# A change to a kernel

A Trainium2 kernel in raw Bass. Each change is traced through the code before it is run; then its result is given, and at the end why.

## The inputs

From the reference program:

~~~python
D_MODEL = 1024
BATCH = 1
SEQ = 512
DEPTH = 1
HEAD_DIM = 64
A_HEADS = 8
A_KV_HEADS = 2
A_WINDOW = 128
B_HEADS = 8
B_KV_GROUPS = 2
CMP_BLOCK = 32
CMP_STRIDE = 16
CMP_HIDDEN = 256
SLC_BLOCK = 64
SLC_TOPK = 16
NSA_WINDOW = 512
NUM_BUCKETS = 32
MAX_DISTANCE = 128
D_FF = 2816
CONV_WIDTH = 3
Q_BLOCK = 128
EPS = 1e-6
NEG = -1e30
BIG = 1e30
A_Q_DIM = A_HEADS * HEAD_DIM
A_KV_DIM = A_KV_HEADS * HEAD_DIM
B_Q_DIM = B_HEADS * HEAD_DIM
B_KV_DIM = B_KV_GROUPS * HEAD_DIM
B_GATE_DIM = 3 * B_HEADS
IN_SPLITS = (A_Q_DIM, A_KV_DIM, A_KV_DIM, B_Q_DIM, B_KV_DIM, B_KV_DIM, B_KV_DIM, B_KV_DIM, B_KV_DIM, B_KV_DIM, B_GATE_DIM, D_MODEL, D_MODEL)
IN_DIM = sum(IN_SPLITS)
IN_OFFSETS = tuple(int(o) for o in np.cumsum(IN_SPLITS)[:-1])
MEM_TOKENS = 256
ROPE_THETA = 10000.0
RMS_EPS = 1e-6
NEG_INF = -1e30
MLA_HEADS = 8
Q_LORA = 256
KV_LORA = 128
MLA_NOPE = 64
MLA_ROPE = 32
MLA_QK = MLA_NOPE + MLA_ROPE
MLA_V = 64
MLA_W = MLA_HEADS * MLA_V
DIFF_HEADS = 4
DIFF_D = 32
def setup_inputs(seed=0):
    out = dict(first_inputs(seed))
    for name, value in second_inputs(seed + 1).items():
        if name != "x":
            out[name + "_2"] = value
    return out
def setup_inputs(seed=0):
    import zlib
    import numpy as np
    out = dict(_drawn_inputs(seed))
    spreads = {}
    factors = {'norm_mix': 8.0,
     'attn_sinks': 8.0,
     'cmp_pos_k': 8.0,
     'norm_ffn': 3.42,
     'conv_b': 6.588,
     'norm_g_2': 8.0,
     'mla_q_norm_g_2': 8.0,
     'mla_kv_norm_g_2': 8.0,
     'mla_qn_g_2': 8.0,
     'mla_kn_g_2': 8.0,
     'diff_qn_g_2': 8.0,
     'diff_kn_g_2': 8.0,
     'diff_lambda_2': 3.683,
     'diff_subln_g_2': 8.0,
     'mem_norm_g_2': 8.0,
     'mem_qn_g_2': 8.0,
     'mem_kn_g_2': 8.0}
    for name, (base, spread) in spreads.items():
        noise = np.random.default_rng([zlib.crc32(name.encode()), seed]).standard_normal(out[name].shape)
        drawn = base * np.exp(spread * noise) if base else spread * noise
        out[name] = __import__('jax').numpy.asarray(drawn.astype(out[name].dtype))
    for name, factor in factors.items():
        out[name] = (out[name] * factor).astype(out[name].dtype)
    return out
~~~

## The kernel

This version passes the check below. Parts that the changes do not touch are left out, as marked.

~~~python
import math
import numpy as np
import concourse.bass as bass
from concourse import mybir
F = mybir.dt.float32
R = mybir.dt.float32r
I32 = mybir.dt.int32
ALU = mybir.AluOpType
ACT = mybir.ActivationFunctionType
AX = mybir.AxisListType
P = 128
SEQ = 512
# ... lines 13 to 23 left out
EPS = 1e-6
# ... lines 25 to 65 left out
class Chain:
    def __init__(self, eng, sem):
        self.eng, self.sem, self.n = eng, sem, 0
    def link(self, ins):
        self.n += 1
        ins.then_inc(self.sem, 1)
        self.eng.wait_ge(self.sem, self.n)
def build(nc, t, out):
    from contextlib import ExitStack
    ctx = ExitStack()
    with ctx:
        def sb(name, shape, dt=F):
            return ctx.enter_context(nc.sbuf_tensor(name, shape, dt))
        def sem(name):
            return ctx.enter_context(nc.semaphore(name))
# ... lines 81 to 84 left out
        with nc.sbuf_tensor("FX", [P, 8, SEQ], F) as FX:
            pass
        FXR = sb("FXR", [P, 8, SEQ], R)
        r_keep = nc.dram_tensor("r_keep", [P, SEQ], F, kind="Internal").ap()
# ... lines 89 to 101 left out
        PB = sb("PB", [P, 7 * SEQ])
# ... lines 103 to 105 left out
        BONE = sb("BONE", [P, P])
# ... lines 107 to 114 left out
        SS = sb("SS", [P, 64])
# ... lines 116 to 119 left out
        PS = ctx.enter_context(nc.psum_tensor("PS", [P, 8, SEQ], F))
# ... lines 121 to 129 left out
        YT, YSQ = PB[:, 5 * SEQ:6 * SEQ], PB[:, 6 * SEQ:7 * SEQ]
        W2 = YT.rearrange("p (w h n) -> p w h n", w=2, h=2)
        def hi(tile):
            return BHI[:, tile, :] if tile < 24 else HHI[:, tile - 24, :] if tile < 32 else XR[:, 2 * (tile - 32), :]
        def lo(tile):
            return BLO[:, tile, :] if tile < 24 else HLO[:, tile - 24, :] if tile < 32 else XR[:, 2 * (tile - 32) + 1, :]
# ... lines 136 to 144 left out
        def col(name, j=0):
            return CL[:, COL[name] + j:COL[name] + j + 1]
# ... lines 147 to 162 left out
        r_fin, r_out, r_in = sem("r_fin"), sem("r_out"), sem("r_in")
# ... lines 164 to 183 left out
        y_out, stored = sem("y_out"), sem("stored")
        stacked = [sem(f"stacked{h}") for h in range(4)]
        paired = [sem(f"paired{h}") for h in range(4)]
        diag = sem("diag")
        x_fin, x_out, x_in, m_tok = sem("x_fin"), sem("x_out"), sem("x_in"), sem("m_tok")
# ... lines 189 to 198 stand in the diff
                        place=CAUSAL["place"] + [(2, 256 + 32 * q_) for q_ in range(4)], groups=[[1, 4, 5, 6, 7], [0, 2], [3]])
        WINDOW = dict(spans=[(0, 128), (0, 256), (128, 256), (256, 256)],
                      place=[(0, 0), (0, 128), (1, 0), (1, 256)], groups=[[0, 1], [2, 3]])
        MEMORY = dict(spans=[(0, 256)] * 4, place=[(0, 0), (0, 256), (1, 0), (1, 256)], groups=[[0, 1], [2, 3]])
# ... lines 203 to 213 left out
        def turned_slot(name, m):
            if name != "ab":
                return GROUP[name][1][m["n"] % 2]
            return PT_AB[m["i"] % 2] if m["i"] else 18
# ... lines 218 to 225 left out
        def halves(m):
            own = m["rows"].start
# ... lines 228 to 232 left out
        ab = []
        heads = [(0, r, g) for r in range(4) for g in range(2)] + [(1, r, g) for r in range(4) for g in range(2)]
        for y, (blk, r, g) in enumerate(heads):
            rows = slice(g * DH, g * DH + DH)
            base = dict(qs=part(g, 4 * blk + r), y=y, rows=rows, ytile=4 * blk + r, bank=6 + y % 2, bias=y, h=4 * g + r, scale=DH ** -0.5)
            if blk == 0:
                ab.append(dict(base, kind="bias", ks=[part(w, K_AT[8][g]) for w in (0, 1)], v=vtok(0, g),
                               nkb=4, kb=window_kb, b0=[128, 0, 0, 0], sink=True, first=True, last=True, **WINDOW))
            else:
                for b, tile in ((1, 9), (2, 10)):
                    ab.append(dict(base, kind="bias", ks=[part(w, K_AT[tile][g]) for w in (0, 1)],
                                   v=vtok(b, g), nkb=4, kb=causal_kb,
                                   b0=[384 - 128 * q_ for q_ in range(4)], gate=12 * g + 3 * r + b,
                                   first=b == 1, last=b == 2, **(WITH_CMP if b == 1 else CAUSAL)))
                ab[-2].update(cmp=12 * g + 3 * r, kcs=[part(w, 22)[:, KC + 32 * g:KC + 32 * g + 32] for w in (0, 1)])
        DQ, DK, DV, MQ, MK, MV, Y_DM, Y_MEM, PT_DM, CQ, CKV = 20, 8, 10, 12, 22, 23, 20, 12, (0, 1280), (16, 15), 14
# ... lines 249 to 251 left out
        dm = []
        for h in range(4):
            for m in range(2):
                dv = whole(DV, 2).rearrange("p (t n) -> p t n", t=NT)
                dm.append(dict(kind="bias", h=h, stack=STACK[h][2 * m:2 * m + 2],
                               v=lambda kb, h=h, dv=dv: dv[:, kb, (h // 2) * P:(h // 2 + 1) * P],
                               nkb=4, kb=causal_kb, b0=[384 - 128 * q_ for q_ in range(4)], scale=32 ** -0.5,
                               y=h, rows=slice(64 * (h % 2), 64 * (h % 2) + 64), ytile=Y_DM + h // 2, ztile=4 + h // 2,
                               bank=6 + h % 2, first=m == 1, last=m == 1, mode=("hold", "sub")[m], diff=True, **CAUSAL))
        for h in range(4):
            rows = slice(64 * (h % 2), 64 * (h % 2) + 64)
            mv = whole(MV).rearrange("p (t n) -> p t n", t=2)
            dm.append(dict(kind="bias", b0=[0, 0, 0, 0], h=h, pair=(lo(24 + h), lo(28 + h)),
                           v=lambda kb, h=h, mv=mv: mv[:, kb, (h // 2) * P:(h // 2 + 1) * P],
                           nkb=2, kb=lambda kb: (0, SEQ), scale=64 ** -0.5, y=4 + h, rows=rows,
                           ytile=Y_MEM + h // 2, ztile=6 + h // 2, bank=6 + h % 2, first=True, last=True, **MEMORY))
        mla = []
        for h in range(NH):
            mla.append(dict(kind="bias", q=[part(w, LQ + h)[0:96] for w in (0, 1)],
                            k=[part(w, LK[h])[0:96] for w in (0, 1)],
                            v=lambda kb, h=h: whole(LV[kb])[:, (h // 2) * P:(h // 2 + 1) * P],
                            nkb=4, kb=causal_kb, b0=[384 - 128 * q_ for q_ in range(4)], scale=96 ** -0.5,
# ... lines 274 to 281 stand in the diff
            for i, m in enumerate(maps):
                m["g0"], m["t0"] = ng, nt
                m["s_free"], m["t_free"] = [], []
                for g, qs in enumerate(m["groups"]):
                    b = m["place"][qs[0]][0]
                    m["s_free"].append(s_bank.get(b))
# ... lines 288 to 293 left out
                m["g1"], m["t1"] = ng, nt
                m["n0"] = m["t0"] if maps is ab else m["t0"] - len([n for n in maps[:i] if "latent" in n or "pair" in n])
                m["i"], m["prev"] = i, maps[i - 1]
                m["slot"] = i % 3 if maps is LATE else (i + 2) % 3 if i >= 9 else i % 2
                m["held"] = [n for n in maps[:i] if n["slot"] == m["slot"]][-1:]
                m["prev2"] = max([n["t1"] for n in maps[:i] if n["slot"] == m["slot"]], default=0)
# ... lines 300 to 306 stand in the diff
                    m["p"].append(at)
                    at += nk
        for m in LATE:
            m["pack"] = True
        GROUP = {"ab": (ab, PT_AB), "late": (LATE, PT_DM)}
        def diff_tile(maps, i):
            if 0 <= i < len(maps) and maps[i].get("diff") and maps[i]["last"] and maps[i]["h"] % 2:
                return maps[i]["h"] // 2
# ... lines 315 to 321 stand in the diff
            if m["slot"] == 2:
                return X[:, 4:8, :].rearrange("p a b -> p (a b)")[:, 0:1280]
# ... lines 324 to 351 left out
        def late(g, tiles, kpart, bank, tb):
# ... lines 353 to 364 left out
        SQUARES_OF = [n for n, h in enumerate(HEADS) if not h["mla"]]
# ... lines 366 to 400 left out
        def turned_block(m, pt, kb):
            q0, q1 = m["kb"](kb)
            if "pack" not in m:
                return BF[:, pt + kb, :]
            at = pt + packed(m, kb, q0 // P)
            return PACK[:, at:at + q1 - q0]
# ... lines 407 to 419 left out
        def _(sp):
# ... lines 421 to 424 left out
            sp.dma_start(RW[:, :], bass.AP(t["rows"].tensor, 0, [[0, P], [1, NROW]])).then_inc(ld_small, 16)
# ... lines 426 to 469 left out
            def stack_heads():
                sp.wait_ge(unit_used, UNIT["wout2"] - 1)
                for h in range(1, 4):
                    if h == 3:
                        sp.wait_ge(unit_used, UNIT["wout2"])
                        sp.wait_ge(ATT["late"]["scores"], mla[2]["g1"])
                    for m in range(2):
                        stack_part(h, m)
            def pair_heads():
                sp.wait_ge(h_lo, 8)
                sp.wait_ge(ATT["late"]["scores"], dm[3]["g1"])
                for h in range(4):
                    rows = slice(64 * (h % 2), 64 * (h % 2) + 64)
                    for w in range(2):
                        sp.dma_start(lo(24 + h)[64 * w:64 * w + 64, :].bitcast(F), part(w, MQ + h // 2)[rows, :].bitcast(F)).then_inc(paired[h], 16)
                sp.wait_ge(ATT["late"]["scores"], dm[5]["g1"])
# ... lines 486 to 506 left out
        def _(pool):
# ... lines 508 to 517 left out
            pool.memset(BONE[0:64, 0:64], 1.0).then_inc(consts, 1)
            pool.wait_ge(consts, 3)
            pool.memset(BONE[64:128, 64:128], 1.0).then_inc(consts, 1)
# ... lines 521 to 534 left out
            def widest(m):
                pool.wait_ge(ATT["late"]["normed"], m["n0"] + 1)
# ... lines 537 to 557 left out
                if h % 2:
                    low_halves(at, at + 1)
                    at += 1
# ... lines 561 to 566 stand in the diff
                    if m["i"] < 2:
                        low_halves(UNIT["wout2"] + m["i"], UNIT["wout2"] + m["i"] + 1)
                elif m.get("mode") == "hold":
# ... lines 570 to 574 left out
                elif "pair" in m:
                    pool.wait_ge(ATT["late"]["normed"], m["n0"] + 1)
                    for q in m["groups"][1]:
# ... lines 578 to 583 stand in the diff
            chain = Chain(act, act_step)
            def stream(c, n=0, i=0):
                if isinstance(c, int) and n == 0 and c >= NPOS:
# ... lines 587 to 590 left out
                act.activation(WHI[:, c % 2, :], RAW[:, c % 2, :], ACT.Copy).then_inc(split_hi, 1)
            def used(c, n=0, i=0):
                act.wait_ge(unit_used, (c + 1) + n * i)
            def norm_tile(k, i, s, done=None):
# ... lines 595 to 601 left out
                act.activation(tile_at(HHI, i, s), x, ACT.Copy, scale=gain_at(NORM_GAIN[k], i, s)).then_inc(n_hi, 1)
                for m in range(per):
                    act.activation(SQ[(n + m) % 2], x, ACT.Square, scale=gain_at("g_final", i, s) if m else 1.0).then_inc(n_sq, 1)
# ... lines 605 to 614 left out
            for kt in range(KT):
                if kt % 2 == 0:
                    act.wait_ge(ld_x[kt // 2], 16)
                act.activation(HHI[:, kt, :], X[:, kt, :], ACT.Copy, scale=col("g_mix", kt)).then_inc(n_hi, 1)
            stream(1)
            for kt in range(KT):
# ... lines 621 to 629 left out
                act.activation(SQ[kt % 2], X[:, kt, :], ACT.Square).then_inc(n_sq, 1)
# ... lines 631 to 638 left out
            for c in range(13):
                if c != 1:
                    stream(u + (c + 3 if c else 4))
                if c < 11:
                    act.wait_ge(scaled, c + 1)
                    ps = PS[:, c % 4, :]
                    if c < 8:
                        act.activation(hi(c)[0:64, :], ps[0:64, :], ACT.Copy)
                        act.activation(lo(c)[64:128, :], ps[64:128, :], ACT.Copy).then_inc(proj_hi, 1)
# ... lines 648 to 670 left out
            for tk in range(NT):
                act.activation(V_TOK[:, tk, :], PS[:, 4 + tk, 0:384], ACT.Copy, scale=RT[:, tk:tk + 1]).then_inc(v_hi, 1)
# ... lines 673 to 682 left out
            act.activation(FX[0:64, 6, :], PS[64:128, 2, :], ACT.Copy).then_inc(cmp_half, 1)
            act.wait_ge(cmp_sum, 1)
            act.activation(FX[0:64, 6, :], FX[0:64, 7, :], ACT.Gelu_apprx_tanh).then_inc(gelu_done, 1)
            def attention(name):
# ... lines 687 to 700 stand in the diff
                        pt = turned_slot(name, m)
                        for g, qs in enumerate(m["groups"]):
                            act.wait_ge(A["turned"], m["t0"] + g + 1)
                            for q in [q for q in qs if q <= 4]:
                                for to, src in turned_aps(m, pt, q):
                                    ins = act.activation(to, src, ACT.Copy)
                            ins.then_inc(A["p_hi"], 1)
                    if name == "ab" and i == 1:
                        act.wait_ge(gelu_t, 1)
                        act.activation(FX[:, 7, 0:256], PS[:, 2, 0:256], ACT.Copy).then_inc(gelu_copied, 1)
# ... lines 711 to 717 left out
                    if name == "ab" and i == LATE_K:
                        act.wait_ge(A["scores"], ab[8]["g0"])
# ... lines 720 to 723 left out
                    if i + 1 < len(maps):
                        m = maps[i + 1]
                        for g, qs in enumerate(m["groups"]):
                            act.wait_ge(A["biased"], m["g0"] + g + 1)
# ... lines 728 to 738 left out
                        if name == "late" and i == 0:
                            stream(UNIT["wout2"])
                            tanh_gate(5)
                            for tk in range(NT):
# ... lines 743 to 746 left out
                                act.activation(whole(LV[tk]), PS[:, (4, 5, 6, 7)[tk], :], ACT.Copy).then_inc(vm_hi, 1)
                        if name == "late" and i == 1:
                            stream(UNIT["wout2"] + 1)
                        if name == "late" and i == mla[6]["i"]:
                            act.wait_ge(A["scores"], maps[i]["g0"])
                            act.dma_start(X[:, 0:4, :], x_keep[:, 0:4, :]).then_inc(x_in, 16)
# ... lines 753 to 764 stand in the diff
                        act.wait_ge(A["pv"], m["n"])
                        for half, qs in halves(m):
                            ins = act.activation(blocks_of(yt[rows, :], qs), blocks_of(PS[half:half + DH, m["bank"], :], qs), ACT.Copy)
                        ins.then_inc(A["y_hi"], 1)
                    if name == "ab":
                        for u in fills(i - 1):
                            stream(ga_unit(u) + 2)
                    if name == "ab" and UA_FILL.get(i - 1, 0) % 2:
                        stream(UNIT["ua"] + UA_FILL[i - 1] // 2 + 2)
                    if name == "ab" and 0 <= i - 7 < 2 * NH and i % 2:
                        gate_a((i - 7) // 2)
# ... lines 776 to 795 stand in the diff
                s = j % 2
                for e in range(2):
# ... lines 798 to 805 left out
                for e in range(2):
                    act.wait_ge(merge_dve, 6 * j + 3 + e)
                    act.activation(hi(14 + 2 * j + e), FX[:, 4 + 2 * e + s, :], ACT.Copy).then_inc(merge_act, 1)
# ... lines 809 to 812 left out
            def tanh_gate(z):
# ... lines 814 to 816 left out
                act.activation(YT, FX[:, z, :], ACT.Tanh).then_inc(z_tanh, 1)
# ... lines 818 to 828 left out
            def ffn(i):
                for s in range(2):
# ... lines 831 to 846 left out
                    act.activation(dst, FX[:, 6 + s, :], ACT.Copy).then_inc(ffn_act, 1)
# ... lines 848 to 865 left out
            def square_free(k):
                at = SQUARES_OF.index(k)
                if at:
                    last = SQUARES_OF[at - 1]
                    act.wait_ge(h_nrm if HEADS[last]["rope"] else h_rin, last + 1)
            def head_square(k):
# ... lines 872 to 876 left out
                act.activation(scratch(k)[0][:, 0:n], tok[:, 0:n], ACT.Square).then_inc(h_sq, 1)
                if "v" in h:
# ... lines 879 to 881 left out
                    act.activation(v, src, ACT.Copy).then_inc(h_v, 1)
            def head_root(k):
                act.wait_ge(h_rin, k + 1)
                n = 16 if HEADS[k]["mla"] else 64
                act.activation(SS[:, 0:n], SS[:, 0:n], ACT.Sqrt).then_inc(h_rs, 1)
# ... lines 887 to 1023 left out
        def _(dve):
            chain = Chain(dve, dve_step)
# ... lines 1026 to 1072 left out
            def low_from_psum(dst_lo, dst_hi, src):
                return dve.tensor_tensor(dst_lo, src, dst_hi.bitcast(F), ALU.subtract)
            for c in range(11):
# ... lines 1076 to 1080 left out
                ps = PS[:, c % 4, :]
# ... lines 1082 to 1116 left out
            dve.tensor_tensor(FX[0:64, 7, :], PS[0:64, 2, :], FX[0:64, 6, :], ALU.add).then_inc(cmp_sum, 1)
            def biased(A, m):
# ... lines 1119 to 1123 left out
                if m["prev2"]:
                    dve.wait_ge(A["turned"], m["prev2"])
# ... lines 1126 to 1130 left out
                for g, qs in enumerate(m["groups"]):
# ... lines 1132 to 1144 left out
                    ins.then_inc(A["biased"], 1)
            def normed(A, m):
# ... lines 1147 to 1152 left out
                if m.get("mode") == "hold":
                    dve.reciprocal(stat(m, WT), stat(m, SUM)).then_inc(first_sums, 1)
# ... lines 1155 to 1184 left out
            def attention(name):
                maps, pts = GROUP[name]
                A = ATT[name]
                for i in range(-1, len(maps) + 3):
# ... lines 1189 to 1203 left out
                    if name == "ab" and i == 2:
                        dve.wait_ge(cmp_hi, 1)
                        for g in range(2):
                            rows, kc = slice(64 * g, 64 * g + 64), slice(KC + 32 * g, KC + 32 * g + 32)
                            for half in (slice(0, 64), slice(64, 128)):
                                low_from_psum(lo(22)[half, kc], hi(22)[rows, kc], PS[rows, 2, 32 * g:32 * g + 32])
# ... lines 1210 to 1228 stand in the diff
                        dve.wait_ge(A["y_hi"], m["y"] + 1)
                        for half, qs in halves(m):
                            ins = low_from_psum(blocks_of(yl[rows, :], qs), blocks_of(yh[rows, :], qs),
                                                blocks_of(PS[half:half + DH, m["bank"], :], qs))
                        ins.then_inc(A["y_lo"], 1)
# ... lines 1234 to 1245 left out
                    if name == "ab" and i - 1 in UA_FILL:
# ... lines 1247 to 1251 left out
                        dve.wait_ge(ga_sig, n + 1)
                        dve.scalar_tensor_tensor(out=X[:, n, :], in0=X[:, n, :], scalar=1.0, in1=PS[:, ua_bank(n), :],
                                                 op0=ALU.add, op1=ALU.mult).then_inc(ua_done, 1)
# ... lines 1255 to 1276 stand in the diff
                ang = COS[:, :, 0:16]
                link(dve.tensor_tensor(ang, KR[:, :, 0:1].broadcast_to([P, NT, 16]),
                                       row("inv", 16)[:, None, :].broadcast_to([P, NT, 16]), ALU.mult))
                magic = 1.5 * 2.0 ** 23
                c1, c2, c3 = 6.28125, float(np.float32(2 * math.pi - 6.28125)), 0.0
                c3 = 2 * math.pi - c1 - c2
                for n, dst, shift in ((1, COS, 0.25), (2, SIN, 0.0)):
# ... lines 1284 to 1291 left out
                    if n == 2:
                        dve.memset(SS[:, :], 1.0).then_inc(ang_ready, 1)
            for j in range(4):
# ... lines 1295 to 1310 left out
                for e in range(2):
                    dve.wait_ge(merge_dve, 6 * j + 1 + e)
                    dve.scalar_tensor_tensor(out=FX[:, 4 + 2 * e + s, :], in0=X[:, 2 * j + e, :], scalar=0.5,
                                             in1=FX[:, 4 + 2 * e + s, :], op0=ALU.mult, op1=ALU.add).then_inc(merge_dve, 1)
                for e in range(2):
                    dve.wait_ge(merge_act, 4 * j + 3 + e)
                    n = 14 + 2 * j + e
                    low_from_psum(lo(n), hi(n), FX[:, 4 + 2 * e + s, :]).then_inc(merge_dve, 1)
            def residual(name, per, done, k=None):
                def one(i):
                    for s in range(2):
                        dve.wait_ge(unit_used, UNIT[name] + 2 * per * i + per * (s + 1))
                        x = tile_at(X, i, s)
                        dve.tensor_tensor(x, PS[:, s, :], x, ALU.add).then_inc(done, 1)
# ... lines 1325 to 1336 left out
            def ffn(i):
                for s in range(2):
# ... lines 1339 to 1342 left out
                    for tap in (1, 0):
                        for e in range(2):
# ... lines 1345 to 1352 left out
                            dve.scalar_tensor_tensor(out=y, in0=PS[:, 2 * e + s, 0:SEQ - sh], scalar=cv[:, tap:tap + 1],
                                                     in1=y, op0=ALU.mult, op1=ALU.add).then_inc(ffn_dve, 1)
# ... lines 1355 to 1361 left out
                    low_from_psum(l_, h_, FX[:, 6 + s, :]).then_inc(ffn_dve, 1)
# ... lines 1363 to 1372 left out
            def down_add(i, s):
# ... lines 1374 to 1376 left out
                dve.tensor_tensor(x, PS[:, s, :], x, ALU.add).then_inc(x2_done, 1)
# ... lines 1378 to 1380 left out
            def head_norm(k):
# ... lines 1382 to 1385 left out
                dve.wait_ge(h_sq, 1 + len([n for n in HEADS[:k] if not n["mla"]]))
# ... lines 1387 to 1606 left out
        def _(pe):
# ... lines 1608 to 1738 left out
            def turn(A, m):
                pr = prob(m)
                for g, qs in enumerate(m["groups"]):
                    if "pair" in m and g == 1:
                        pe.wait_ge(mem_half, m["h"] + 1)
                    elif "latent" in m and g == 2:
                        pe.wait_ge(wide_last, 1 + len([n for n in LATE[:m["i"]] if "latent" in n]))
                    else:
                        pe.wait_ge(A["normed"], m["n0"] + g + 1)
                    if m["t_free"][g]:
                        pe.wait_ge(A["p_hi"], m["t_free"][g])
                    elif "bias" in m:
                        pe.wait_ge(ga_done, 1 if m.get("sink") else 8)
                    for q in qs:
                        if q >= 4:
                            if q == 4:
                                ins = pe.transpose(PS[:, 5, 256:384], prob_cmp(m), IDN[:, :])
                            continue
                        (b, o), (k0, nk) = m["place"][q], m["spans"][q]
                        for j in range(nk // P):
# ... lines 1759 to 1797 stand in the diff
                            ins = pe.matmul(blocks_of(PS[half:half + DH, m["bank"], :], seen), m["v"](kb),
                                            blocks_of(turned_block(m, pt, kb), seen), start=m["first"] and kb == 0,
                                            stop=m["last"] and kb == m["nkb"] - 1, skip_group_check=True)
                if "cmp" in m:
                    own = m["rows"].start
# ... lines 1803 to 1806 left out
                ins.then_inc(A["pv"], 1)
            def attention(name):
                maps, pts = GROUP[name]
                A = ATT[name]
                for i in range(0 if name == "late" else -2, len(maps) + 2):
                    if name == "late" and i == 0:
                        scores(A, maps[2])
                        pe.wait_ge(scaled, SCALED["z"] + 8)
# ... lines 1815 to 1833 stand in the diff
                        turn(A, maps[i])
                    if name == "ab":
                        up_a(A, i)
                    if name == "ab":
                        for u in FILL.get(i, []):
                            gate_a(u)
                    if name == "ab" and i in (0, 1):
                        compressed(i)
                    if diff_tile(maps, i - 3) is not None:
# ... lines 1843 to 1853 stand in the diff
                    if name == "ab" and i == len(maps):
                        gate_b(0, 1)
            def gate_b(j, e):
                unit_T(UNIT["merge"] + 3 * j + e, 4 * (j % 2) + e, H).then_inc(unit_used, 1)
            def up_a(A, i):
                if i in UA_FILL:
                    n = UA_FILL[i]
                    c = UNIT["ua"] + n // 2
                    if n == 7:
                        pe.wait_ge(A["biased"], ab[-1]["g1"])
                    else:
                        pe.wait_ge(A["y_lo"], 8 + n)
# ... lines 1866 to 1873 left out
            for j in range(4):
# ... lines 1875 to 1879 left out
                else:
                    pe.wait_ge(ATT["ab"]["y_lo"], 16)
# ... lines 1882 to 1885 left out
            def dense(name, acts, done, order, tile_ready):
                c0 = UNIT[name]
                unit_T(c0, 0, acts, subs=order, tile_ready=tile_ready).then_inc(unit_used, 1)
                unit_T(c0 + 1, 1, acts).then_inc(unit_used, 1)
                with pe.Fori(1, 4) as i:
                    for s in range(2):
                        pe.wait_ge(done, 2 * i + (s - 1))
                        unit_T(c0 + s, s, acts, 2, i).then_inc(unit_used, 1)
# ... lines 1894 to 1896 left out
            def ffn(i):
                for s in range(2):
                    if not isinstance(i, int):
                        pe.wait_ge(ffn_dve, 12 * i + (6 * s - 12 + 4))
                    for e in range(2):
                        first = isinstance(i, int) and s == 0 and e == 0
                        unit_T(u + 2 * s + e, 2 * e + s, H, 4, i, norm=1 if first else None).then_inc(unit_used, 1)
# ... lines 1904 to 2027 left out
            scores(A, LATE[0])
            pe.wait_ge(scaled, SCALED["z"] + 7)
            unit_T(tail("z5"), 3, H, subs=range(0, 4), last=False)
            scores(A, LATE[1])
            unit_T(tail("z5"), 3, H, subs=range(4, 8), first=False).then_inc(unit_used, 1)
# ... lines 2033 to 2045 stand in the diff
    d = np.maximum(dist, 1).astype(np.float32)
    large = 16 + (np.log(d / np.float32(16)) / np.float32(math.log(8.0)) * np.float32(16)).astype(np.int32)
# ... lines 2048 to 2110 left out
    rows = np.concatenate([a["mla_qn_g_2"][0], a["mla_kn_g_2"][0], a["diff_qn_g_2"][0], a["diff_kn_g_2"][0],
                           a["mem_qn_g_2"][0], a["mem_kn_g_2"][0], a["attn_sinks"][0], inv,
                           a["diff_lambda_2"][0].reshape(-1)])[None]
# ... lines 2114 to 2128 left out
~~~

## The check

Each version is built for the chip and then run in the instruction-level simulator with its race detector on. The run must end, and the outputs must be finite and agree with the reference within bounds. A version can fail by a data race, a semaphore race, a deadlock, NaN or inf, wrong values, a read of memory that it has not written, or a refusal by the build. The simulator fills memory that was never written with NaN and refuses most reads of bytes that still belong to an earlier tile.

## Change 1, to the kernel above

~~~diff
--- before.py
+++ after.py
@@ -189,10 +189,11 @@
         ATT = {g: {s: sem(f"{g}_{s}") for s in
                    ("scores", "biased", "exped", "normed", "turned", "p_hi", "p_lo", "pv", "y_f", "y_hi", "y_lo")}
                for g in ("ab", "late")}
+        dm_root, pool_step = sem("dm_root"), sem("pool_step")
         dm_sq, dm_tot, dm_rin, dm_rstd, dm_spread, dm_read, dm_y, dm_hi, dm_lo, k_mm = [sem(s) for s in
             ("dm_sq", "dm_tot", "dm_rin", "dm_rstd", "dm_spread", "dm_read", "dm_y", "dm_hi", "dm_lo", "k_mm")]
-        LATE_ORDER = [("mla", 0), ("mla", 1), ("diff", 0), ("mla", 2), ("mla", 3), ("diff", 1), ("mla", 4), ("diff", 2),
-                      ("mla", 5), ("diff", 3), ("mla", 6), ("mem", 0), ("mem", 1), ("mem", 2), ("mem", 3), ("mla", 7)]
+        LATE_ORDER = [("mla", 0), ("mla", 1), ("mla", 2), ("mla", 3), ("diff", 0), ("diff", 1), ("mla", 4), ("mla", 5),
+                      ("diff", 2), ("diff", 3), ("mla", 6), ("mla", 7), ("mem", 0), ("mem", 1), ("mem", 2), ("mem", 3)]
         CAUSAL = dict(spans=[(0, 128), (0, 256), (0, 384), (0, 512)], place=[(0, 0), (2, 0), (0, 128), (1, 0)],
                       groups=[[1], [0, 2], [3]])
         WITH_CMP = dict(spans=CAUSAL["spans"] + [(0, 32)] * 4,
@@ -274,8 +275,10 @@
                             y=h, rows=slice(64 * (h % 2), 64 * (h % 2) + 64), ytile=LQ + h // 2, ztile=h // 2,
                             bank=6 + h % 2, first=True, last=True, latent=True, **CAUSAL))
         LATE = [m for n, h in LATE_ORDER for m in (dm[2 * h:2 * h + 2] if n == "diff" else dm[8 + h:9 + h] if n == "mem" else [mla[h]])]
-        for n, m in enumerate([m for m in LATE if m["last"]]):
-            m["y"], m["bank"] = n, 6 + n % 2
+        turned = [m for m in LATE if m["last"]]
+        for n, m in enumerate(turned):
+            m["y"], m["bank"], m["end"], m["mate"] = n // 2, 6 + n // 2 % 2, n % 2 == 1, turned[n - 1]
+        ENDS = turned[1::2]
         for maps in (ab, LATE):
             n = ng = nt = 0
             s_bank, t_bank = {}, {}
@@ -300,7 +303,7 @@
                 if m.get("mode") != "hold":
                     n += 1
                 m["n"] = n
-                if maps is LATE and not m.get("diff"):
+                if maps is LATE and m.get("end") and not m.get("diff"):
                     m["yf"] = 1 + len([n for n in maps[:i] if "yf" in n])
                 at, m["p"] = 0, []
                 for k0, nk in m["spans"]:
@@ -315,7 +318,8 @@
             return None
         LAST_THIRD = max(m["i"] for m in LATE if m["slot"] == 2)
         DIFF_AT = [m["i"] for m in LATE if m.get("diff") and m["last"] and m["h"] % 2]
-        DIFF_BANK = [LATE[DIFF_AT[0]]["bank"], 5]
+        SUM_BANK = [LATE[j]["bank"] for j in DIFF_AT]
+        SPREAD_BANK = [SUM_BANK[0], 5]
         def prob(m):
             if m["slot"] == 2 and "latent" not in m and "diff" not in m and "pair" not in m:
                 return FX[:, 5:8, :].rearrange("p a b -> p (a b)")[:, 0:1280]
@@ -561,6 +565,18 @@
             low_halves(at, UNIT["mem"])
             pool.wait_ge(split_lo, UNIT["down2"] + 1)
             low_halves(UNIT["down2"] + 1, UNIT["wout2"])
+            chain = Chain(pool, pool_step)
+            def newton(tile):
+                x, y, t = SS[:, 0:8], SS[:, 8:16], SS[:, 16:24]
+                pool.wait_ge(dm_rin, tile + 1)
+                for n in range(3):
+                    chain.link(pool.tensor_tensor(t, y, y, ALU.mult))
+                    chain.link(pool.tensor_tensor(t, t, x, ALU.mult))
+                    chain.link(pool.tensor_scalar(t, t, -0.5, 1.5, ALU.mult, ALU.add))
+                    ins = pool.tensor_tensor(y, y, t, ALU.mult)
+                    if n < 2:
+                        chain.link(ins)
+                ins.then_inc(dm_root, 1)
             for m in LATE:
                 if "latent" in m:
                     widest(m)
@@ -578,6 +594,8 @@
                         ap = prob_of(m, q)
                         ins = pool.tensor_scalar(ap, ap, stat(m, WT)[:, q:q + 1], None, ALU.mult)
                     ins.then_inc(mem_half, 1)
+                if diff_tile(LATE, m["i"] - 3) is not None:
+                    newton(diff_tile(LATE, m["i"] - 3))
             low_halves(UNIT["wout2"] + 2, NPOS)
         @block.scalar
         def _(act):
@@ -687,14 +705,16 @@
                 maps, pts = GROUP[name]
                 A = ATT[name]
                 for i in range(-1, len(maps) + (3 if name == "late" else 2)):
-                    tile = diff_tile(maps, i - 4)
+                    tile = diff_tile(maps, i - 5)
                     if tile is not None:
-                        act.wait_ge(dm_rin, tile + 1)
-                        act.activation(YSQ.rearrange("p (g e) -> p g e", g=8), SS[:, 0:8, None].broadcast_to([P, 8, 64]),
-                                       ACT.Sqrt).then_inc(dm_rstd, 1)
+                        act.wait_ge(dm_root, tile + 1)
+                        act.activation(YSQ.rearrange("p (g e) -> p g e", g=8), SS[:, 8:16, None].broadcast_to([P, 8, 64]),
+                                       ACT.Copy).then_inc(dm_rstd, 1)
                     if 0 <= i - 1 < len(maps) and maps[i - 1].get("mode") != "hold":
                         m = maps[i - 1]
-                        if m["n"] > 2:
+                        if name == "late" and m["y"]:
+                            act.wait_ge(A["pv"], m["y"])
+                        if name == "ab" and m["n"] > 2:
                             act.wait_ge(A["pv"], m["n"] - 2)
                         if name == "ab" and i - 1 == 1:
                             act.wait_ge(A["pv"], 1)
@@ -753,12 +773,12 @@
                         if name == "late" and i == LAST_THIRD + 1:
                             act.wait_ge(A["turned"], maps[LAST_THIRD]["t1"])
                             act.dma_start(X[:, 4:8, :], x_keep[:, 4:8, :]).then_inc(x_in, 16)
-                        if name == "late" and i == DIFF_AT[1] + 5:
-                            act.wait_ge(dm_lo, 2)
-                            act.dma_start(YT, r_keep).then_inc(r_in, 16)
                         if "bias" in m and m["last"] and m["bias"] + 1 < 16 and m["bias"] >= 1:
                             act.wait_ge(A["biased"], m["g0"])
                             bias_load(m["bias"] + 1)
+                    if name == "late" and i == DIFF_AT[1] + 6:
+                        act.wait_ge(dm_lo, 2)
+                        act.dma_start(YT, r_keep).then_inc(r_in, 16)
                     if name == "ab" and 0 <= i - 2 < len(maps) and maps[i - 2]["last"]:
                         m = maps[i - 2]
                         rows, yt = m["rows"], hi(m["ytile"])
@@ -776,20 +796,17 @@
                     if tile is not None:
                         act.wait_ge(dm_y, tile + 1)
                         act.activation(hi(Y_DM + tile), YT, ACT.Copy).then_inc(dm_hi, 1)
-                    if name == "late" and 0 <= i - 2 < len(maps) and maps[i - 2]["last"]:
+                    if name == "late" and 0 <= i - 2 < len(maps) and maps[i - 2].get("end"):
                         m = maps[i - 2]
-                        rows, yt = m["rows"], hi(m["ytile"])
-                        act.wait_ge(A["pv"], m["n"])
                         if m.get("diff"):
-                            if m["h"] == 2:
+                            act.wait_ge(A["pv"], m["y"] + 1)
+                            if m["h"] == 3:
                                 act.wait_ge(dm_lo, 1)
-                            act.activation(YT[rows, :], PS[rows, m["bank"], :], ACT.Copy).then_inc(A["y_hi"], 1)
-                            if m["h"] % 2:
-                                act.wait_ge(A["y_hi"], m["y"] + 1)
-                                act.activation(YSQ, YT, ACT.Square).then_inc(dm_sq, 1)
+                            act.activation(YT, PS[:, m["bank"], :], ACT.Copy).then_inc(A["y_hi"], 1)
+                            act.activation(YSQ, PS[:, m["bank"], :], ACT.Square).then_inc(dm_sq, 1)
                         else:
                             act.wait_ge(A["y_f"], m["yf"])
-                            act.activation(yt[rows, :], PS[rows, m["bank"], :], ACT.Copy).then_inc(A["y_hi"], 1)
+                            act.activation(hi(m["ytile"]), PS[:, m["bank"], :], ACT.Copy).then_inc(A["y_hi"], 1)
             attention("ab")
             u = UNIT["merge"]
             for j in range(4):
@@ -1210,19 +1227,18 @@
                         for q in range(NT):
                             ins = dve.tensor_copy(v_cmp(q)[32 * q:32 * q + 32, :], PS[0:32, 2, P:2 * P])
                         ins.then_inc(cmp_lo, 1)
-                    tile = diff_tile(maps, i - 4)
+                    tile = diff_tile(maps, i - 5)
                     if tile is not None:
                         dve.wait_ge(dm_spread, tile + 1)
-                        dve.scalar_tensor_tensor(out=YT, in0=YT, scalar=col("subln"), in1=PS[:, DIFF_BANK[tile], :],
+                        dve.scalar_tensor_tensor(out=YT, in0=YT, scalar=col("subln"), in1=PS[:, SPREAD_BANK[tile], :],
                                                  op0=ALU.mult, op1=ALU.mult).then_inc(dm_read, 1)
                         dve.wait_ge(dm_read, tile + 1)
                         dve.scalar_tensor_tensor(out=YT, in0=YT, scalar=1.0 - LAM_INIT, in1=FX[:, 4 + tile, :],
                                                  op0=ALU.mult, op1=ALU.mult).then_inc(dm_y, 1)
                     if 0 <= i - 3 < len(maps) and "yf" in maps[i - 3]:
                         m = maps[i - 3]
-                        rows = m["rows"]
                         dve.wait_ge(A["y_hi"], m["y"] + 1)
-                        low_from_psum(lo(m["ytile"])[rows, :], hi(m["ytile"])[rows, :], PS[rows, m["bank"], :]).then_inc(A["y_lo"], 1)
+                        low_from_psum(lo(m["ytile"]), hi(m["ytile"]), PS[:, m["bank"], :]).then_inc(A["y_lo"], 1)
                     if name == "ab" and 0 <= i - 3 < len(maps) and maps[i - 3]["last"]:
                         m = maps[i - 3]
                         rows, yh, yl = m["rows"], hi(m["ytile"]), lo(m["ytile"])
@@ -1255,22 +1271,17 @@
                     if tile is not None:
                         dve.wait_ge(dm_hi, tile + 1)
                         low_from_psum(lo(Y_DM + tile), hi(Y_DM + tile), YT).then_inc(dm_lo, 1)
-                    if name == "late" and 0 <= i - 2 < len(maps) and maps[i - 2]["last"]:
+                    if name == "late" and 0 <= i - 2 < len(maps) and "yf" in maps[i - 2]:
                         m = maps[i - 2]
-                        rows = m["rows"]
-                        ps = PS[rows, m["bank"], :]
-                        if not m.get("diff"):
-                            dve.wait_ge(A["pv"], m["n"])
-                            away = 64 - rows.start
-                            dve.tensor_tensor(ps[:, 0:256], PS[away:away + 64, m["bank"], 0:256], FX[rows, m["ztile"], 0:256],
-                                              ALU.mult)
-                            dve.tensor_tensor(ps[:, 256:512], ps[:, 256:512], FX[rows, m["ztile"], 256:512],
-                                              ALU.mult).then_inc(A["y_f"], 1)
+                        dve.wait_ge(A["pv"], m["y"] + 1)
+                        ps = PS[:, m["bank"], :]
+                        dve.tensor_tensor(ps, ps, FX[:, m["ztile"], :], ALU.mult).then_inc(A["y_f"], 1)
                     if diff_tile(maps, i - 3) is not None:
                         tile = diff_tile(maps, i - 3)
                         dve.wait_ge(dm_tot, tile + 1)
-                        link(dve.tensor_scalar(SS[:, 0:8], PS[:, DIFF_BANK[tile], 0:8], 1.0 / 64, EPS, ALU.mult, ALU.add))
-                        dve.reciprocal(SS[:, 0:8], SS[:, 0:8]).then_inc(dm_rin, 1)
+                        link(dve.tensor_scalar(SS[:, 0:8], PS[:, SUM_BANK[tile], 0:8], 1.0 / 64, EPS, ALU.mult, ALU.add))
+                        dve.tensor_scalar(SS[:, 8:16].bitcast(I32), SS[:, 0:8].bitcast(I32), -0.5, float(0x5F3759DF),
+                                          ALU.mult, ALU.add).then_inc(dm_rin, 1)
             attention("ab")
             def rope_angles():
                 link(dve.tensor_copy(KR[:, :, 0], POS[:, :]))
@@ -1759,39 +1770,35 @@
                             p0 = m["p"][q] + j * P
                             ins = pe.transpose(PS[:, 3 + b, o + j * P:o + (j + 1) * P], pr[:, p0:p0 + P], IDN[:, :])
                     ins.then_inc(A["turned"], 1)
+            def values_of_two(A, m):
+                pe.wait_ge(A["p_hi"], m["t1"])
+                y = m["y"]
+                if y >= 2:
+                    before = ENDS[y - 2]
+                    if "yf" in before:
+                        pe.wait_ge(A["y_lo"], before["yf"])
+                    elif before["h"] == 1:
+                        pe.wait_ge(dm_read, 1)
+                    else:
+                        pe.wait_ge(dm_rin, 2)
+                for kb in range(m["nkb"]):
+                    q0, q1 = m["kb"](kb)
+                    for one in (m["mate"], m):
+                        own = one["rows"].start
+                        ins = pe.matmul(PS[own:own + 64, m["bank"], q0:q1], one["v"](kb)[:, own:own + 64],
+                                        turned_block(one, turned_slot("late", one), kb), start=kb == 0, stop=kb == m["nkb"] - 1,
+                                        skip_group_check=True)
+                ins.then_inc(A["pv"], 1)
             def values(name, A, m, pts):
                 pe.wait_ge(A["p_hi"], m["t1"])
                 y = m["y"]
                 if m["first"] and y >= 2:
-                    if name == "ab":
-                        pe.wait_ge(A["y_lo"], y - 1)
-                    else:
-                        before = [n for n in LATE if n["last"]][y - 2]
-                        if not before.get("diff"):
-                            pe.wait_ge(A["y_lo"], before["yf"])
-                        elif before["h"] % 2 and m["bank"] == DIFF_BANK[before["h"] // 2]:
-                            pe.wait_ge(dm_read, before["h"] // 2 + 1)
-                        else:
-                            pe.wait_ge(A["y_hi"], y - 1)
+                    pe.wait_ge(A["y_lo"], y - 1)
                 if m["first"] and name == "ab" and y > 8:
                     pe.wait_ge(ua_done, y - 8)
                 pt = turned_slot(name, m)
                 for kb in range(m["nkb"]):
                     q0, q1 = m["kb"](kb)
-                    if name == "late" and not m.get("diff"):
-                        own = m["rows"].start
-                        v = m["v"](kb)[:, own:own + 64]
-                        p = turned_block(m, pt, kb)
-                        for half, c0, c1 in ((own, max(q0, 256), q1), (64 - own, q0, 256)):
-                            if c0 < c1:
-                                ins = pe.matmul(PS[half:half + 64, m["bank"], c0:c1], v, p[:, c0 - q0:c1 - q0],
-                                                start=kb == 0, stop=kb == m["nkb"] - 1 or c1 <= 256 and kb == 1,
-                                                skip_group_check=True)
-                        continue
-                    if name == "late":
-                        ins = pe.matmul(PS[:, m["bank"], q0:q1], m["v"](kb), turned_block(m, pt, kb), start=m["first"] and kb == 0,
-                                        stop=m["last"] and kb == m["nkb"] - 1, skip_group_check=True)
-                        continue
                     for half, qs in halves(m):
                         seen = [q for q in qs if q0 <= q * P < q1]
                         if seen:
@@ -1815,19 +1822,19 @@
                         pe.wait_ge(vm_hi, 2)
                     if name == "late" and i == 1:
                         pe.wait_ge(vm_hi, 4)
-                    if name == "late" and i == DIFF_AT[1] + 5:
-                        pe.wait_ge(dm_read, 2)
                     if name == "ab" and i + 2 == 8:
                         pe.wait_ge(cmp_lo, 1)
                     if 0 <= i + 2 < len(maps) and (name, i) != ("late", 0):
                         scores(A, maps[i + 2])
                     if name == "ab":
                         filler(A, i)
-                    if diff_tile(maps, i - 4) is not None:
-                        tile = diff_tile(maps, i - 4)
+                    if diff_tile(maps, i - 5) is not None:
+                        tile = diff_tile(maps, i - 5)
                         pe.wait_ge(dm_rstd, tile + 1)
+                        if tile == 1:
+                            pe.wait_ge(A["p_hi"], mla[7]["t1"])
                         for tk in range(NT):
-                            ins = pe.matmul(PS[:, DIFF_BANK[tile], tk * P:(tk + 1) * P], YSQ[:, tk * P:(tk + 1) * P],
+                            ins = pe.matmul(PS[:, SPREAD_BANK[tile], tk * P:(tk + 1) * P], YSQ[:, tk * P:(tk + 1) * P],
                                             IDN[:, :], start=True, stop=True, skip_group_check=True)
                         ins.then_inc(dm_spread, 1)
                     if 0 <= i < len(maps) and maps[i].get("mode") != "hold":
@@ -1843,11 +1850,13 @@
                         tile = diff_tile(maps, i - 3)
                         pe.wait_ge(dm_sq, tile + 1)
                         for tk in range(NT):
-                            ins = pe.matmul(PS[:, DIFF_BANK[tile], 2 * tk:2 * tk + 2], YSQ[:, tk * P:(tk + 1) * P], BONE[:, 0:P:64],
+                            ins = pe.matmul(PS[:, SUM_BANK[tile], 2 * tk:2 * tk + 2], YSQ[:, tk * P:(tk + 1) * P], BONE[:, 0:P:64],
                                             start=True, stop=True, skip_group_check=True)
                         ins.then_inc(dm_tot, 1)
-                    if 0 <= i - 1 < len(maps) and maps[i - 1].get("mode") != "hold":
+                    if name == "ab" and 0 <= i - 1 < len(maps):
                         values(name, A, maps[i - 1], pts)
+                    if name == "late" and 0 <= i - 1 < len(maps) and maps[i - 1].get("end"):
+                        values_of_two(A, maps[i - 1])
                     if name == "ab":
                         for u in TAIL.get(i, []):
                             gate_a(u)
@@ -2033,13 +2042,12 @@
             pe.wait_ge(h_lo, 8)
             value_part()
             attention("late")
-            pe.wait_ge(dm_lo, 2)
+            pe.wait_ge(A["biased"], LATE[-1]["g1"])
             YO = [Y_DM, Y_DM + 1, Y_MEM, Y_MEM + 1]
             yo = lambda j: (hi(LQ + j), lo(LQ + j)) if j < 4 else (hi(YO[j - 4]), lo(YO[j - 4]))
-            dense("wout2", yo, y_out, [4, 5, 6, 7, 0, 1, 2, 3],
-                  {4: (A["biased"], LATE[-1]["g1"]), 6: (A["y_lo"], max(dm[8]["yf"], dm[9]["yf"])),
-                   7: (A["y_lo"], max(dm[10]["yf"], dm[11]["yf"])), 0: (A["y_lo"], max(m["yf"] for m in mla[:4])),
-                   2: (A["y_lo"], mla[5]["yf"]), 3: (A["y_lo"], mla[7]["yf"])})
+            dense("wout2", yo, y_out, range(8),
+                  {0: (A["y_lo"], mla[3]["yf"]), 2: (A["y_lo"], mla[5]["yf"]), 3: (A["y_lo"], mla[7]["yf"]), 4: (dm_lo, 2),
+                   6: (A["y_lo"], dm[9]["yf"]), 7: (A["y_lo"], dm[11]["yf"])})
     return nc
 def _t5_bucket(dist):
     dist = np.maximum(dist, 0)
~~~

### Trace

1. Hunks in order.
 - Semaphores `dm_root` and `pool_step` are added, and `LATE_ORDER` is reordered.
 - Late maps get `y`, `bank`, `end` and `mate` per pair; `yf` exists only on non-diff ends.
 - `DIFF_BANK` splits into `SUM_BANK` and `SPREAD_BANK`.
 - Pool gains `newton` on SS[:, 0:24].
 - ACT: `tile` moves from i-4 to i-5, Sqrt becomes Copy, `pv` waits change, the `r_keep` load moves, and y copies cover all 128 rows.
 - DVE: full-row y_f and y_lo; the reciprocal becomes an int32 seed.
 - PE: `values_of_two`, the spread moves to i-5, and the wait on dm_read 2 goes.
 - `wout2` takes its tiles in order 0 to 7 with new ready values.

2. Numbering. Indices are mla0-3 = 0-3, d0 = 4,5, d1 = 6,7, mla4,5 = 8,9, d2 = 10,11, d3 = 12,13, mla6,7 = 14,15, mem0-3 = 16-19. Ends are 1,3,7,9,13,15,17,19 with y 0..7 and banks 6,7,6,7,6,7,6,7. `yf` is 1,2 (mla1, mla3), 3 (mla5), 4 (mla7), 5 and 6 (mem1, mem3). `DIFF_AT` is [7, 13], `SUM_BANK` [6, 6], `SPREAD_BANK` [6, 5].

3. Can a mate's turned block be overwritten before its values run? The slot is `m["n"] % 2`: mla0 has n=1, mla1 n=2, mla2 n=3 and reuses mla0's. ACT now waits `pv >= m["y"]`, so mla2 and mla3 wait for 1, d0/d1 for 2, mem2/mem3 for 7. pv rises once per end, and PE issues pair y-1 before it needs p_hi of pair y. Neither overwrite nor cycle: pair 0 runs at PE i=2, and p_hi(2) comes at ACT i=3.

4. Accumulation. Each head writes 64 rows, at `own` 0 or 64, so quadrants 0-1 or 2-3. The Trainium skill's PSUM page says start clears bits only over the quadrants written, so the interleaved groups do not disturb each other. kb=0 covers all 512 columns; causal kb=1 starts at 128 and adds. The mate's V slice is its own 64 columns. Sound.

5. Bank reuse.
 - y=2 (PE i=8) waits y_lo 1; y=3 (i=10) waits y_lo 2.
 - y=4 (i=14) has `before["h"] == 1` and waits dm_read 1, DVE's read of the tile 0 spread in bank 6.
 - y=5 waits y_lo 3. y=6 (i=18) waits dm_rin 2, after DVE's linked read of the sums.
 - y=7 waits y_lo 4, set in DVE iteration 18 for index 15.

 The sum matmul at i=10 overwrites bank 6 columns 0:8 after dm_sq, which stands on the Square that follows the YT copy on ACT's FIFO queue. Both bank reads are over.

6. Is bank 5 free for the tile 1 spread at PE i=18? Causal maps put q=1 at place b=2, so bank 5. The last such map is mla7, turned at i=15, and the new wait on `mla[7]["t1"]` covers ACT's read. MEMORY uses b 0 and 1, banks 3 and 4. The removed dm_read 2 wait protected a later causal turn, and none remains.

7. YT and YSQ. Tile 0 writes both at ACT i=9; YSQ is rewritten at i=12 after dm_root 1, hence after dm_rin 1 and the sum's read of it. At i=15, h==3 waits dm_lo 1, which follows dm_y, dm_read and dm_spread. The `r_keep` load at i=19 waits dm_lo 2; it had to leave `if i + 1 < len(maps)`, since 20 < 20 is false. It does run.

8. Newton. DVE writes x in SS[:, 0:8], linked, then the seed in 8:16 and raises dm_rin. Bits near 1e9 pass through fp32 with rounding of tens of units, a relative seed error near 1e-5, far below the seed's own 3%. Three steps take 3.4% to about 2e-3, 5e-6, then fp32 level. The product is y·(1.5 − 0.5xy²), correct for x = mean + EPS. Each dependent Pool op is linked, and the last increments dm_root. SS[:, 16:24] is written before it is read. GpSimd touches only SBUF. DVE refills x for tile 1 after dm_tot 2, hence dm_sq 2, which ACT issues after its Copy of tile 0. No race there. SS users in the left-out lines cannot be checked.

9. Does the blocking Pool wait close a cycle? `newton(0)` stands at m.i=10, after the hold work. It needs DVE iteration 10, PE's sum at i=10, dm_sq from ACT i=9 and pv 3 from PE i=8, none of which needs Pool work past index 10. `newton(1)` stands at m.i=16 after mem_half 1, which is what PE `turn(16)` needs before the sum at i=16. mem_half 2 is wanted only at PE i=17. ACT i=12 and 18 wait dm_root 1 and 2, both already reachable; PE then spreads in the same iteration and DVE takes dm_spread. The loops open.

10. Full-row outputs. y_f at DVE i-2 waits pv y+1, ACT waits y_f yf, and y_lo at i-3 waits y_hi y+1; y_hi rises once per end, diff included, so the counts match. PS times FX[:, ztile] has one PSUM input, a legal form. ztile and ytile are shared by h//2, so one write serves both heads. Tile LQ+0 is overwritten only after mla0 and mla1; LQ+1..3 also fall after their queries' scores.

11. Reordering against fixed waits. mla[6] still has index 14 with the same set scored before it, so the X[:, 0:4] reload holds. LAST_THIRD stays 17. Stack head 3 waits on mla[2] scores, now index 2, ahead of d3 at PE i=10. dm[3] and dm[5] have indices 7 and 11, later than or equal to before. mem0 is scored at PE i=14. PE i=0 now scores mla2 after `h_lo` 8; the readiness lines inside `scores` are left out. Adjacent diff pairs bring holds 4 and 6 two apart; probability slots i%3 still give distance 3, while `stat` addressing is left out.

12. `wout2`: tile 0 waits y_lo 2 and covers tile 1 too; tiles 2 and 3 wait 3 and 4; tile 4 waits dm_lo 2 and covers 5; 6 and 7 wait 5 and 6. The `biased` wait in front frees the score banks. Every key read exists: mla[3], mla[5], mla[7], dm[9] and dm[11] are all ends.

13. Weighing. No fault follows from the printed lines. The riskiest new access is the tile 1 spread into bank 5, closed by `pe.wait_ge(A["p_hi"], mla[7]["t1"])`. The residue is unseen SS or `stat` use and the int32 seed form. The forecast is a run that ends with matching outputs.

Verdict before the run: it passes the check (chance of passing: 77 in 100).

### Result

The version passed the check. It also gave the right result on a Trainium2 chip.

## Why change 1 passed

A near version deadlocked:

~~~text
DeadlockException: Deadlock detected!
simulate(): machine quiescent with 8 timeline(s) still parked — deadlock:
  The program has branches, so an instruction said to be still to come may never run.
  Core 0: DVE is stuck at I-4215 (TensorScalarPtr, kernel.py:1606): r_in (Sem150) is 0 and must be >= 16. Nothing found on this core adds to it.
  Core 0: PE is stuck at I-8656 (RegisterAlu, just before kernel.py:1620): y_out (Sem197) is 0 and must be >= 1. DVE I-4218 (TensorTensor, kernel.py:1614) would add 1, but comes 2 instructions after I-4215, where DVE is stuck; 7 more instructions would add to it.
[cut]
~~~

From that version to this one:

~~~diff
--- before.py
+++ after.py
@@ -774,10 +774,10 @@
                             act.wait_ge(A["turned"], maps[LAST_THIRD]["t1"])
                             act.dma_start(X[:, 4:8, :], x_keep[:, 4:8, :]).then_inc(x_in, 16)
-                        if name == "late" and i == DIFF_AT[1] + 6:
-                            act.wait_ge(dm_lo, 2)
-                            act.dma_start(YT, r_keep).then_inc(r_in, 16)
                         if "bias" in m and m["last"] and m["bias"] + 1 < 16 and m["bias"] >= 1:
                             act.wait_ge(A["biased"], m["g0"])
                             bias_load(m["bias"] + 1)
+                    if name == "late" and i == DIFF_AT[1] + 6:
+                        act.wait_ge(dm_lo, 2)
+                        act.dma_start(YT, r_keep).then_inc(r_in, 16)
                     if name == "ab" and 0 <= i - 2 < len(maps) and maps[i - 2]["last"]:
                         m = maps[i - 2]
~~~

The easiest place to break was the reload of `YT` from `r_keep`. `diff_tile(maps, i - 5)` puts tile 1's last ACT work at i = 13 + 5 = 18. There ACT itself raises `dm_hi`, which DVE needs before `dm_lo` reaches 2. The reload stands earlier in the body than that copy, so at i = 18 its `act.wait_ge(dm_lo, 2)` would wait on ACT's own later work (not run). It therefore moved to `DIFF_AT[1] + 6` = 19.

`LATE` has 20 maps. Inside `if i + 1 < len(maps)` the test at i = 19 is 20 < 20, so Python emits no DMA. The passing code places `if name == "late" and i == DIFF_AT[1] + 6:` one level out, in a loop that runs to i = 22, and the DMA is issued.

The near version differs only in that nesting. Its message fits exactly: DVE waits for `r_in` at 16, it is 0, and "Nothing found on this core adds to it". PE then waits for `y_out`, whose first increment comes 2 instructions after the DVE instruction that is stuck. The rule comes from the code and the message: a build-time branch that is never true removes the only increment of a semaphore that is waited on.

The trace in hindsight. The forecast was right. Step 7 decided it: it saw that the load "had to leave `if i + 1 < len(maps)`, since 20 < 20 is false", which is the near version's fault. Recounted, the pair ends, `yf` values, banks 6 and 5, and iterations 12, 16, 18 and 19 agree with the code.



Step 4 used `causal_kb`, step 8 other users of `SS`, and step 11 the inside of `scores` and the `stat` addressing, all left out. The simulator pass and the correct chip result settle these doubts for this program, the int32 seed form included.

To carry over. When work in an unrolled pipeline moves to a later iteration, evaluate every enclosing guard at the new index, and check that the only increment of each awaited semaphore is still emitted. Check too that its wait does not precede work on the same engine that the wait depends on.
